# Early output-projection units split into three passes and spread across the attention steps

A Trainium2 kernel in raw Bass, reviewed for correctness before it was run.

## The reference

~~~python
import math
import jax, jax.numpy as jnp
from jax import lax
import numpy as np
D_MODEL = 1024
BATCH = 1
SEQ = 512
DEPTH = 2
DA_HEADS = 4
DA_QK = 64
DA_V = 2 * DA_QK
DA_WIDTH = DA_HEADS * DA_V
ROPE_DIM = DA_QK // 4
ROPE_THETA = 500000.0
Q_BLOCK = 128
SC_WIDTH = 256
SC_CONV = 3
S5_WIDTH = 256
S5_GROUP = 16
S5_GROUPS = S5_WIDTH // S5_GROUP
S5_STATE = 64
M2_HEADS = 4
M2_HEAD_DIM = 64
M2_WIDTH = M2_HEADS * M2_HEAD_DIM
M2_GROUPS = 2
M2_STATE = 128
M2_CONV = 4
M2_CHUNK = 128
M2_XBC = M2_WIDTH + 2 * M2_GROUPS * M2_STATE
D_MIX = DA_WIDTH + SC_WIDTH + S5_WIDTH + M2_WIDTH
OFF_Q = 0
OFF_K = OFF_Q + DA_WIDTH
OFF_V = OFF_K + DA_WIDTH
OFF_SC = OFF_V + DA_WIDTH
OFF_S5 = OFF_SC + 3 * SC_WIDTH
OFF_M2Z = OFF_S5 + S5_WIDTH
OFF_M2XBC = OFF_M2Z + M2_WIDTH
OFF_M2DT = OFF_M2XBC + M2_XBC
D_PROJ = OFF_M2DT + M2_HEADS
D_FF = 2816
FFN_CONV = 3
EPS = 1e-6
kernel_name = "hybrid_parallel_heads_diffattn_shortconv_s5_ssd"
def rmsnorm(x, g):
    xf = x.astype(jnp.float32)
    y = xf * lax.rsqrt(jnp.mean(xf * xf, axis=-1, keepdims=True) + EPS)
    return (y * g.astype(jnp.float32)).astype(x.dtype)
def causal_dwconv(x, w):
    k_w, ch = w.shape
    return lax.conv_general_dilated(
        x, w[:, None, :].astype(x.dtype), window_strides=(1,), padding=[(k_w - 1, 0)],
        dimension_numbers=('NWC', 'WIO', 'NWC'), feature_group_count=ch)
def rope_tables(seq):
    inv = 1.0 / (ROPE_THETA ** (jnp.arange(0, ROPE_DIM, 2, dtype=jnp.float32) / ROPE_DIM))
    ang = jnp.arange(seq, dtype=jnp.float32)[:, None] * inv[None, :]
    return jnp.cos(ang), jnp.sin(ang)
def partial_rope(x, cos, sin):
    xr = x[..., :ROPE_DIM].astype(jnp.float32)
    half = ROPE_DIM // 2
    x1, x2 = xr[..., :half], xr[..., half:]
    c = cos[:, None, None, :]
    s = sin[:, None, None, :]
    rot = jnp.concatenate([x1 * c - x2 * s, x1 * s + x2 * c], axis=-1).astype(x.dtype)
    return jnp.concatenate([rot, x[..., ROPE_DIM:]], axis=-1)
def diff_attention(q, k, v, lam, lambda_init, sub_g):
    bsz, seq, nh, _, d = q.shape
    nb = seq // Q_BLOCK
    scale = d ** -0.5
    qb = q.reshape(bsz, nb, Q_BLOCK, nh, 2, d).transpose(1, 0, 2, 3, 4, 5)
    kpos = jnp.arange(seq)
    def block(args):
        qi, i = args
        s = jnp.einsum('bqhcd,bkhcd->bhcqk', qi, k).astype(jnp.float32) * scale
        qpos = i * Q_BLOCK + jnp.arange(Q_BLOCK)
        s = jnp.where(kpos[None, :] <= qpos[:, None], s, -jnp.inf)
        p = jax.nn.softmax(s, axis=-1)
        a = p[:, :, 0] - lam * p[:, :, 1]
        return jnp.einsum('bhqk,bkhe->bqhe', a.astype(v.dtype), v)
    o = lax.map(block, (qb, jnp.arange(nb)))
    o = o.transpose(1, 0, 2, 3, 4).reshape(bsz, seq, nh, 2 * d)
    o = rmsnorm(o, sub_g) * (1.0 - lambda_init)
    return o.reshape(bsz, seq, nh * 2 * d)
def s5_mixer(u, lam_re, lam_im, log_dt, b_re, b_im, c_re, c_im, d_skip, w_glu, b_glu):
    bsz, seq, _ = u.shape
    f32 = jnp.float32
    uf = u.astype(f32).reshape(bsz, seq, S5_GROUPS, S5_GROUP)
    lam = lax.complex(lam_re.astype(f32), lam_im.astype(f32))
    dt = jnp.exp(log_dt.astype(f32))[:, None]
    lam_bar = jnp.exp(lam * dt)
    b = lax.complex(b_re.astype(f32), b_im.astype(f32))
    b_bar = ((lam_bar - 1.0) / lam)[..., None] * b
    bu = jnp.einsum('bsgh,gph->bsgp', uf.astype(jnp.complex64), b_bar)
    a = jnp.broadcast_to(lam_bar, bu.shape)
    def comb(e1, e2):
        a1, x1 = e1
        a2, x2 = e2
        return a2 * a1, a2 * x1 + x2
    _, xs = lax.associative_scan(comb, (a, bu), axis=1)
    c = lax.complex(c_re.astype(f32), c_im.astype(f32))
    y = jnp.einsum('bsgp,ghp->bsgh', xs, c).real \
        + d_skip.astype(f32).reshape(S5_GROUPS, S5_GROUP) * uf
    y = y.reshape(bsz, seq, S5_WIDTH)
    g = jax.nn.gelu(y)
    out = g * jax.nn.sigmoid(g @ w_glu.astype(f32) + b_glu.astype(f32))
    return out.astype(u.dtype)
def segsum(a):
    cs = jnp.cumsum(a, axis=-1)
    seg = cs[..., :, None] - cs[..., None, :]
    n = a.shape[-1]
    return jnp.where(jnp.tril(jnp.ones((n, n), dtype=bool)), seg, -jnp.inf)
def ssd_chunked(x, a, b, c):
    bsz, seq, nh, hp = x.shape
    ns = b.shape[-1]
    nc = seq // M2_CHUNK
    x = x.reshape(bsz, nc, M2_CHUNK, nh, hp)
    b = b.reshape(bsz, nc, M2_CHUNK, nh, ns)
    c = c.reshape(bsz, nc, M2_CHUNK, nh, ns)
    a = a.reshape(bsz, nc, M2_CHUNK, nh).transpose(0, 3, 1, 2)
    a_cs = jnp.cumsum(a, axis=-1)
    decay = jnp.exp(segsum(a))
    scores = jnp.einsum('bclhn,bcshn->bhcls', c, b) * decay
    y_diag = jnp.einsum('bhcls,bcshp->bclhp', scores, x)
    decay_states = jnp.exp(a_cs[..., -1:] - a_cs)
    states = jnp.einsum('bclhn,bhcl,bclhp->bchpn', b, decay_states, x)
    chunk_decay = jnp.exp(a_cs[..., -1])
    def step(h, inp):
        st, dec = inp
        return dec[..., None, None] * h + st, h
    h0 = jnp.zeros((bsz, nh, hp, ns), jnp.float32)
    _, h_in = lax.scan(step, h0, (states.transpose(1, 0, 2, 3, 4), chunk_decay.transpose(2, 0, 1)))
    h_in = h_in.transpose(1, 0, 2, 3, 4)
    y_off = jnp.einsum('bclhn,bchpn,bhcl->bclhp', c, h_in, jnp.exp(a_cs))
    return (y_diag + y_off).reshape(bsz, seq, nh, hp)
def mamba2_mixer(z, xbc, dt_raw, conv_w, conv_b, dt_bias, a_log, d_skip, norm_g):
    bsz, seq, _ = z.shape
    f32 = jnp.float32
    xbc = jax.nn.silu((causal_dwconv(xbc, conv_w) + conv_b.astype(xbc.dtype)).astype(f32))
    xs = xbc[..., :M2_WIDTH].reshape(bsz, seq, M2_HEADS, M2_HEAD_DIM)
    bm = xbc[..., M2_WIDTH:M2_WIDTH + M2_GROUPS * M2_STATE].reshape(bsz, seq, M2_GROUPS, M2_STATE)
    cm = xbc[..., M2_WIDTH + M2_GROUPS * M2_STATE:].reshape(bsz, seq, M2_GROUPS, M2_STATE)
    rep = M2_HEADS // M2_GROUPS
    bm = jnp.repeat(bm, rep, axis=2)
    cm = jnp.repeat(cm, rep, axis=2)
    dt = jax.nn.softplus(dt_raw.astype(f32) + dt_bias.astype(f32))
    a = -jnp.exp(a_log.astype(f32))
    y = ssd_chunked(xs * dt[..., None], a * dt, bm, cm)
    y = y + d_skip.astype(f32)[:, None] * xs
    y = y.reshape(bsz, seq, M2_WIDTH)
    y = rmsnorm(y * jax.nn.silu(z.astype(f32)), norm_g)
    return y.astype(z.dtype)
def setup_inputs(seed: int = 0) -> dict:
    key = jax.random.key(seed)
    ks = iter(jax.random.split(key, 48))
    f32 = jnp.float32
    def nrm(shape, scale):
        return jax.random.normal(next(ks), shape, f32) * scale
    L = DEPTH
    n = jnp.arange(S5_STATE, dtype=f32)
    m2_dt = jnp.exp(jax.random.uniform(next(ks), (L, M2_HEADS), f32, math.log(1e-3), math.log(1e-1)))
    return {
        "x": nrm((BATCH, SEQ, D_MODEL), 1.0),
        "ln1_g": 1.0 + nrm((L, D_MODEL), 0.02),
        "w_in": nrm((L, D_MODEL, D_PROJ), D_MODEL ** -0.5),
        "qk_norm_g": 1.0 + nrm((L, 2, DA_QK), 0.02),
        "da_lambda": nrm((L, 4, DA_QK), 0.1),
        "subln_g": 1.0 + nrm((L, DA_V), 0.02),
        "sc_conv_w": nrm((L, SC_CONV, SC_WIDTH), SC_CONV ** -0.5),
        "s5_lam_re": -0.5 + nrm((L, S5_GROUPS, S5_STATE), 0.01),
        "s5_lam_im": math.pi * n + nrm((L, S5_GROUPS, S5_STATE), 0.01),
        "s5_log_dt": jax.random.uniform(next(ks), (L, S5_GROUPS), f32, math.log(1e-3), math.log(1e-1)),
        "s5_b_re": nrm((L, S5_GROUPS, S5_STATE, S5_GROUP), (2 * S5_GROUP) ** -0.5),
        "s5_b_im": nrm((L, S5_GROUPS, S5_STATE, S5_GROUP), (2 * S5_GROUP) ** -0.5),
        "s5_c_re": nrm((L, S5_GROUPS, S5_GROUP, S5_STATE), (2 * S5_STATE) ** -0.5),
        "s5_c_im": nrm((L, S5_GROUPS, S5_GROUP, S5_STATE), (2 * S5_STATE) ** -0.5),
        "s5_d": nrm((L, S5_WIDTH), 1.0),
        "s5_w_glu": nrm((L, S5_WIDTH, S5_WIDTH), S5_WIDTH ** -0.5),
        "s5_b_glu": nrm((L, S5_WIDTH), 0.01),
        "m2_conv_w": nrm((L, M2_CONV, M2_XBC), M2_CONV ** -0.5),
        "m2_conv_b": nrm((L, M2_XBC), 0.01),
        "m2_dt_bias": m2_dt + jnp.log(-jnp.expm1(-m2_dt)),
        "m2_a_log": jnp.log(jax.random.uniform(next(ks), (L, M2_HEADS), f32, 1.0, 16.0)),
        "m2_d": 1.0 + nrm((L, M2_HEADS), 0.1),
        "m2_norm_g": 1.0 + nrm((L, M2_WIDTH), 0.02),
        "w_out": nrm((L, D_MIX, D_MODEL), D_MIX ** -0.5),
        "ln2_g": 1.0 + nrm((L, D_MODEL), 0.02),
        "ffn_w_gate": nrm((L, D_MODEL, D_FF), D_MODEL ** -0.5),
        "ffn_w_up": nrm((L, D_MODEL, D_FF), D_MODEL ** -0.5),
        "ffn_conv_w": nrm((L, FFN_CONV, D_FF), FFN_CONV ** -0.5),
        "ffn_w_down": nrm((L, D_FF, D_MODEL), D_FF ** -0.5),
    }
def reference(x, ln1_g, w_in, qk_norm_g, da_lambda, subln_g, sc_conv_w,
              s5_lam_re, s5_lam_im, s5_log_dt, s5_b_re, s5_b_im, s5_c_re, s5_c_im,
              s5_d, s5_w_glu, s5_b_glu, m2_conv_w, m2_conv_b, m2_dt_bias, m2_a_log,
              m2_d, m2_norm_g, w_out, ln2_g, ffn_w_gate, ffn_w_up, ffn_conv_w, ffn_w_down):
    bsz, seq, _ = x.shape
    cos, sin = rope_tables(seq)
    for l in range(DEPTH):
        h = rmsnorm(x, ln1_g[l])
        proj = h @ w_in[l]
        q = proj[..., OFF_Q:OFF_K].reshape(bsz, seq, DA_HEADS, 2, DA_QK)
        k = proj[..., OFF_K:OFF_V].reshape(bsz, seq, DA_HEADS, 2, DA_QK)
        v = proj[..., OFF_V:OFF_SC].reshape(bsz, seq, DA_HEADS, DA_V)
        q = partial_rope(rmsnorm(q, qk_norm_g[l, 0]), cos, sin)
        k = partial_rope(rmsnorm(k, qk_norm_g[l, 1]), cos, sin)
        lam_p = da_lambda[l].astype(jnp.float32)
        lambda_init = 0.8 - 0.6 * math.exp(-0.3 * l)
        lam = jnp.exp(jnp.sum(lam_p[0] * lam_p[1])) - jnp.exp(jnp.sum(lam_p[2] * lam_p[3])) + lambda_init
        o_a = diff_attention(q, k, v, lam, lambda_init, subln_g[l])
        sc_b = proj[..., OFF_SC:OFF_SC + SC_WIDTH]
        sc_c = proj[..., OFF_SC + SC_WIDTH:OFF_SC + 2 * SC_WIDTH]
        sc_h = proj[..., OFF_SC + 2 * SC_WIDTH:OFF_S5]
        o_b = sc_b * causal_dwconv(sc_c * sc_h, sc_conv_w[l])
        o_c = s5_mixer(proj[..., OFF_S5:OFF_M2Z], s5_lam_re[l], s5_lam_im[l], s5_log_dt[l],
                       s5_b_re[l], s5_b_im[l], s5_c_re[l], s5_c_im[l], s5_d[l],
                       s5_w_glu[l], s5_b_glu[l])
        o_d = mamba2_mixer(proj[..., OFF_M2Z:OFF_M2XBC], proj[..., OFF_M2XBC:OFF_M2DT],
                           proj[..., OFF_M2DT:D_PROJ], m2_conv_w[l], m2_conv_b[l],
                           m2_dt_bias[l], m2_a_log[l], m2_d[l], m2_norm_g[l])
        mixed = jnp.concatenate([o_a.astype(x.dtype), o_b.astype(x.dtype),
                                 o_c.astype(x.dtype), o_d.astype(x.dtype)], axis=-1)
        x = x + mixed @ w_out[l]
        h2 = rmsnorm(x, ln2_g[l])
        g = causal_dwconv(h2 @ ffn_w_gate[l], ffn_conv_w[l])
        x = x + (jax.nn.silu(g) * (h2 @ ffn_w_up[l])) @ ffn_w_down[l]
    return x
_drawn_inputs = setup_inputs
def setup_inputs(seed=0):
    import zlib
    import numpy as np
    out = dict(_drawn_inputs(seed))
    spreads = {}
    factors = {'qk_norm_g': 3.908,
     'subln_g': 4.395,
     's5_lam_re': 64.0,
     's5_lam_im': 40.824,
     's5_log_dt': 43.856,
     's5_b_re': 56.184,
     's5_b_im': 57.08,
     's5_c_re': 56.608,
     's5_c_im': 57.816,
     's5_b_glu': 64.0,
     'm2_conv_b': 8.0,
     'm2_d': 6.594,
     'm2_norm_g': 5.089,
     'ln2_g': 3.127}
    for name, (base, spread) in spreads.items():
        noise = np.random.default_rng([zlib.crc32(name.encode()), seed]).standard_normal(out[name].shape)
        drawn = base * np.exp(spread * noise) if base else spread * noise
        out[name] = __import__('jax').numpy.asarray(drawn.astype(out[name].dtype))
    for name, factor in factors.items():
        out[name] = (out[name] * factor).astype(out[name].dtype)
    return out
~~~

## The kernel before

This version passed the check below.

Parts that the change does not touch are left out, as marked.

~~~python
from contextlib import ExitStack
import numpy as np
import concourse.bass as bass
from concourse import mybir
F32 = mybir.dt.float32
F32R = mybir.dt.float32r
BF16 = mybir.dt.bfloat16
ALU = mybir.AluOpType
ACT = mybir.ActivationFunctionType
AX = mybir.AxisListType.X
L = 2
D, T, P = 1024, 512, 128
KD = D // P
NQ = T // P
HEADS, QK = 4, 64
ROPE = 16
ROT0, ROT1 = QK - ROPE, QK + ROPE
THETA = 500000.0
SJ, SH = 8, 32
M2H, M2P = 4, 64
FF, FHALF = 22, 11
MIXC, MIXA, MIXB, MIXD = 0, 2, 6, 8
MIXED = 10
KLATE, KEARLY = MIXB, MIXED - MIXB
STEPS = HEADS * NQ
CH, NC = 4, T // 4
BLOCKS = 3
GROUPS = -(-2 * SJ // BLOCKS)
BESIDE = [1, 5, 7, 9, 13, STEPS - 1]
GATES = 3
V_BANK = [0, 1, 6, 7]
HEAD_BANK = [0, 0, 2, 6]
WHOLE_MEAN = 5
EPS = 1e-6
NIN = 28
FINE, COARSE = 32, 16
NT = FINE + COARSE
NEG = -1e30
INV2PI = float(np.float32(1 / (2 * np.pi)))
ROUND = float(1.5 * 2**23)
C1 = 6.28125
C2 = float(np.float32(np.round((2 * np.pi - C1) * 2**21) / 2**21))
C3 = float(np.float32(2 * np.pi - C1 - C2))
PI_CAP = 3.1415925
CONSTS, _o = {}, 0
for _name, _n in [("ident", P), ("ones", P), ("tri", P), ("block", P), ("cap", P), ("pick", 4)]:
    CONSTS[_name] = slice(_o, _o + _n)
    _o += _n
NCONST = _o
PARAMS, _o = {}, 0
for _name, _n in [("g1", KD), ("g2", KD), ("qkg", 2), ("partg", 2), ("subg", 1), ("oneml", 1), ("scw", 6),
                  ("s5d", 2), ("bglu", 2), ("m2w", 24), ("m2b", 6),
                  ("dtb", M2H), ("alog", M2H), ("m2d", 2), ("m2g", 2), ("ffw", 3 * FF), ("wdt", KD * M2H)]:
    PARAMS[_name] = (_o, _n)
    _o += _n
NPAR = _o
PRE, _o = {}, 0
for _name, _n in [("dal", 4 * QK), ("linit", 1), ("mask", P)]:
    PRE[_name] = slice(_o, _o + _n)
    _o += _n
NPRE = _o
RATES = L * SJ
def build(nc, A):
    with ExitStack() as ctx:
# ... lines 65 to 73 left out
        def sem(name):
            return ctx.enter_context(nc.semaphore(name))
# ... lines 76 to 83 left out
        raw = sb("raw", [P, 2, FHALF * P])
        wh = sb("wh", [P, 2, FHALF * P], F32R)
        wl = sb("wl", [P, 2, FHALF * P], F32R)
        qk = sb("qk", [P, 8, T])
        v = sb("v", [P, NQ, HEADS * P])
# ... lines 89 to 94 left out
        G = sb("G", [P, 6, T])
# ... lines 96 to 104 left out
        b_chunk = [sb(f"s5_inputs{n}", [P, BLOCKS, P], at=offsets[t] + (p * FHALF * P + KD * P) * 4)
                   for n, (t, p) in enumerate((t, p) for t in ("raw", "wh", "wl") for p in range(2))]
        sE, rotc, rots, s5t = [sb(f"s5{n}", [P, T], at=offsets["ml"] + i * T * 4) for i, n in enumerate("efgh")]
        ex = [sb(f"ex{i}", [P, T], at=offsets[n] + (FHALF - 1) * T * 4) for i, n in enumerate(("mh", "ml"))]
# ... lines 109 to 158 left out
        bank = [ctx.enter_context(nc.psum_tensor(f"bank{b}", [P, T], F32)) for b in range(8)]
# ... lines 160 to 168 left out
        act_free = [sem(f"act_free{b}") for b in range(8)]
        unit_done, unit_out, resid = sem("unit_done"), sem("unit_out"), sem("resid")
        raw_full = [sem(f"raw_full{p}") for p in range(2)]
        wh_full, wh_free, wl_full = sem("wh_full"), sem("wh_free"), sem("wl_full")
        x_loaded = [sem(f"x_loaded{k}") for k in range(KD)]
        rates_loaded, lam_go, lam_exp, mask_ready = [sem(n) for n in ("rates_loaded", "lam_go", "lam_exp", "mask_ready")]
# ... lines 175 to 195 left out
        s5w_ready, s5w_read, s5im_ready, s5x_ready, s5x_read, s5_summed, y_ready, gelu_done, glu_full = [
            sem(n) for n in ("s5w_ready", "s5w_read", "s5im_ready", "s5x_ready", "s5x_read", "s5_summed",
                             "y_ready", "gelu_done", "glu_full")]
        em_full, em_high, mixed_ready = sem("em_full"), sem("em_high"), sem("mixed_ready")
        partner_in = [sem(f"partner_in{p}") for p in range(2)]
        sqk_ready, sqk_low, qk_rms, qk_done, v_ready = [
# ... lines 202 to 228 left out
        G_FIRST, G_IN, G_OE, G_OL, G_GU, G_DN = (A["w_first"], KD * P), (A["w_in"], KD * P), \
            (A["w_oe"], KEARLY * P), (A["w_ol"], KLATE * P), \
            (A["w_gu"], KD * P), (A["w_dn"], FHALF * P)
        UNITS = []
# ... lines 233 to 238 left out
        COLS = [group[1] for group, _, _ in UNITS]
# ... lines 240 to 243 left out
        def _(sp):
            def weights(g):
                (src, cols), l, i = UNITS[g]
                if g >= 2:
                    sp.wait_ge(wl_full, g - 1)
                s = g % (len(UNITS) // L) - 4
                if 16 <= s < 24:
# ... lines 251 to 291 left out
            for i in range(KD):
                sp.wait_ge(resid, L * 4 * KD - KD + i + 1)
                sp.dma_start(A["out"][:, i, :], x[:, i, :]).then_inc(out_done, 16)
            sp.wait_ge(out_done, 16 * KD)
        @blk.gpsimd
        def _(pool):
# ... lines 298 to 302 left out
            def low():
                g = next(unit)
                p, cols = g % 2, COLS[g]
                pool.wait_ge(wh_full, g + 1)
                if g >= 2:
                    pool.wait_ge(unit_done, g - 1)
                tt(wl[:, p, 0:cols], raw[:, p, 0:cols], wh[:, p, 0:cols].bitcast(F32),
                   ALU.subtract).then_inc(wl_full, 1)
            def after(i):
                own(i)
# ... lines 313 to 406 left out
        def _(pe):
# ... lines 408 to 411 left out
            number = iter(range(len(UNITS)))
            def claim(b, freed, k=1):
                if b in free_at:
                    pe.wait_ge(*free_at[b])
                if freed is xbc_silu:
                    raised(unit_out)
                free_at[b] = (freed, raised(freed, k))
            def unit(b, K, hi, lo, out, ready=None, within=None, each=None):
                g = next(number)
                p = g % 2
                assert b % 2 == p
                pe.wait_ge(wh_full, g + 1)
                claim(b, out)
                parts = [range(K)] if ready is None else [range(K - 1), [K - 1]]
                for part, ks in enumerate(parts):
# ... lines 427 to 437 left out
                    if ks[-1] == K - 1:
                        w.then_inc(wh_free, 1)
                    if within is not None:
                        within()
                    if part == 0:
                        pe.wait_ge(wl_full, g + 1)
                    for k in ks:
                        w = mm(bank[b][:, :], wl[:, p, k * P:(k + 1) * P], hi[:, k, :], start=False, stop=(k == K - 1))
                w.then_inc(unit_done, 1)
            def units(n, K, hi, lo, out, ready=None):
                for i in range(n):
# ... lines 449 to 482 left out
            def s5_kernels(l):
                pe.wait_ge(cf_ready, nth(cf_ready))
                claim(6, kernels_copied)
                for i in range(2):
                    for c in range(2):
# ... lines 488 to 491 left out
            def s5_windows(l, i):
                pe.wait_ge(kernels_copied, l + 1)
                claim(6, local_copied)
                by_time = bank[6][:, :].rearrange("p (j t o) -> p t j o", j=4, t=CH)
                for t in range(CH):
                    w = nc.tensor.transpose(by_time[:, t], kernels[:, i, t:t + CH, :].rearrange("p a b -> p (a b)"), ident)
                w.then_inc(act_bank[6], 1)
            def s5_in(l, i):
                pe.wait_ge(b_copied, GROUPS * (l + 1))
                pe.wait_ge(chunked[i], 16 * 16 * (l + 1))
                claim(2, s5x_ready)
                claim(3, dve_free[3])
                for c in range(2):
                    for j in range(4):
# ... lines 506 to 509 left out
            def s5_out(l, i):
                y = 6 + i
                claim(y, y_copied)
                pe.wait_ge(local_copied, 2 * l + i + 1)
                for j in range(4):
                    mm(bank[y][:, j * NC:(j + 1) * NC], local[i][:, j, :], u_chunks[:, 4 * i + j, :], start=(j == 0), stop=False)
                pe.wait_ge(states_ready, 2 * (l + 1))
                for c, (state, ready, read) in enumerate(((sE, s5x_ready, s5x_read), (s5im, s5im_ready, s5_summed))):
                    pe.wait_ge(ready, nth(ready))
                    for j in range(4):
                        w = mm(bank[y][:, j * NC + 1:(j + 1) * NC], c_state[c][:, 4 * i + j].rearrange("p a b -> p (a b)"),
                               state[:, j * NC:(j + 1) * NC - 1], start=False, stop=(c == 1 and j == 3))
                    w.then_inc(read, 1)
            def s5_glu():
                pe.wait_ge(gelu_done, nth(gelu_done, 2))
                for i in range(2):
                    claim(i, glu_full)
                    for k in range(2):
                        w = mm(bank[i][:, :], wglu[:, k, i * P:(i + 1) * P], u[:, k, :], start=(k == 0), stop=(k == 1))
                    w.then_inc(act_bank[i], 1)
            def m2_sums():
                pe.wait_ge(adt_ready, nth(adt_ready))
                claim(7, dve_free[7])
                mm(bank[7][:, 0:16], tri, adt, start=True, stop=True)
                mm(bank[7][:, 16:32], ones, adt, start=True, stop=True).then_inc(dve_bank[7], 1)
            def m2_turn(t):
                b = (4, 7)[t % 2]
                claim(b, dve_free[b])
                for i in range(4 if t < NQ - 1 else 2):
                    w = nc.tensor.transpose(bank[b][:, i * P:(i + 1) * P], xbc[:, i, t * P:(t + 1) * P], ident)
                w.then_inc(dve_bank[b], 1)
            def m2_states(t):
                pe.wait_ge(xbt_ready, nth(xbt_ready))
                if t % 2 == 0:
                    claim(5, dve_free[5])
                for g in range(2):
                    c = (2 * (t % 2) + g) * P
# ... lines 547 to 550 left out
            def m2_scores(g):
                claim(7, dve_free[7])
                for t in range(NQ):
                    c = slice(t * P, (t + 1) * P)
                    w = mm(bank[7][:, c], xbc[:, 2 + g, c], xbc[:, 4 + g, c], start=True, stop=True)
                w.then_inc(dve_bank[7], 1)
            def m2_decays(h):
                claim(4, m2_exp)
                for t in range(NQ):
                    c = slice(t * P, (t + 1) * P)
# ... lines 561 to 563 left out
            def m2_apply(i):
                pe.wait_ge(mix_ready, nth(mix_ready, 2))
                if i == 0:
                    pe.wait_ge(*free_at[7])
                    pe.wait_ge(*free_at[5])
                claim(5, yz_ready)
                heads = [(2 * i + e, slice(M2P * e, M2P * e + M2P), *m2buf[e]) for e in range(2)]
                for t in range(NQ):
# ... lines 572 to 578 left out
            def m2_norm():
                claim(7, act_free[7])
                for i in range(2):
                    pe.wait_ge(m2sq_ready, nth(m2sq_ready))
                    w = mm(bank[7][:, :], ones, xbc[:, 2 + i, :], start=(i == 0), stop=(i == 1))
                w.then_inc(act_bank[7], 1)
            def qk_mean(l, t):
                if t == WHOLE_MEAN:
                    pe.wait_ge(sqk_ready, 8 * l + t + 1)
                    claim(4, qk_done)
                    mm(bank[4][:, :], block1, G[:, 2, :], start=True, stop=True).then_inc(act_bank[4], 1)
                    return
                pe.wait_ge(sqk_low, nth(sqk_low))
                claim(4, qk_done)
                if t == 0:
                    pe.wait_ge(block_ready, 1)
                mm(bank[4][:, :], block_r[:, :], sq_high[:, :], start=True, stop=False)
                mm(bank[4][:, :], block_r[:, :], sq_low[:, :], start=False, stop=True).then_inc(act_bank[4], 1)
            def v_unit(l, j):
                g = next(number)
                p = g % 2
                pe.wait_ge(wh_full, g + 1)
                passes = ((xl, wh), (xh, wh), (xh, wl))
                for part, (x_part, w_part) in enumerate(passes):
                    if part == 2:
                        pe.wait_ge(wl_full, g + 1)
                    for t in (2, 3, 0, 1):
                        if j == part == 0:
                            claim(V_BANK[t], v_ready)
                        for k in range(2):
                            w = mm(bank[V_BANK[t]][:, :], x_part[:, 2 * j + k, t * P:(t + 1) * P],
                                   w_part[:, p, k * T:(k + 1) * T], start=(j == part == k == 0),
                                   stop=(j == NQ - 1 and part == 2 and k == 1))
                        if j == NQ - 1 and part == 2 and t != 1:
                            w.then_inc(act_bank[V_BANK[t]], 1)
                    if part == 1:
                        w.then_inc(wh_free, 1)
                    if part == 2:
                        w.then_inc(unit_done, 1)
            def token_norm():
                claim(4, token_ready)
                for t in range(NQ):
                    w = mm(bank[4][:, t:t + 1], rbc[:, t * P:(t + 1) * P], ident[:, 0:1], start=True, stop=True)
                w.then_inc(act_bank[4], 1)
            def scores(n):
# ... lines 624 to 627 left out
                last = slice(q * P, (q + 1) * P)
                for b in banks:
                    claim(b, exp_done)
                if q:
                    for c, b in enumerate(banks):
                        mm(bank[b][:, 0:q * P], qs[c], qk[rows[c], 2 * h + 1, 0:q * P], start=True, stop=True)
                for c, b in enumerate(banks):
                    mm(bank[b][:, last], qs[c], qk[rows[c], 2 * h + 1, last], start=True, stop=False)
                for b in banks:
                    mm(bank[b][:, last], cbf[:, 0, :], cbf[:, 1, :], start=False, stop=True).then_inc(dve_bank[b], 1)
            def turn(n):
                pe.wait_ge(probs_ready, nth(probs_ready))
                claim(4, probs_turned)
                for k in range(n % NQ + 1):
                    w = nc.tensor.transpose(bank[4][:, k * P:(k + 1) * P], G[:, 2 * (n % 2), k * P:(k + 1) * P], ident)
                w.then_inc(act_bank[4], 1)
            def attend(l, n):
                h, q = n // NQ, n % NQ
                if n == 0:
                    pe.wait_ge(qk_done, 8 * (l + 1))
                if q == 0:
                    claim(5, head_copied)
                pe.wait_ge(probs_turned, nth(probs_turned))
                for k in range(q + 1):
                    w = mm(bank[5][:, q * P:(q + 1) * P], v[:, k, h * P:(h + 1) * P],
                           G[:, 4 + n % 2, k * P:(k + 1) * P], start=(k == 0), stop=(k == q))
                if q == NQ - 1:
                    w.then_inc(dve_bank[5], 1)
            def head_sum(b):
                pe.wait_ge(osq_ready, nth(osq_ready))
                claim(b, head_ln)
                mm(bank[b][:, :], ones, pad[:, 0, 4:4 + T], start=True, stop=True).then_inc(act_bank[b], 1)
            early_hi, early_lo = mh[:, MIXB:MIXED, :], ml[:, MIXB:MIXED, :]
            for l in range(L):
                if l == 0:
                    unit(0, KD, xh, xl, unit_out, xk_ready, each=first_square)
                else:
                    unit(0, KD, xh, xl, unit_out, xk_ready)
                    rms_sum()
                unit(1, KD, xh, xl, unit_out)
                dt_rows()
                if l == 0:
                    pe.wait_ge(cst_loaded, 16)
                def beside(s):
                    if s == 6:
                        m2_sums()
                    if s in (5, 6, 7, 8, 9):
                        s5_inputs(l, (0, 1, 2, 4, 5)[s - 5])
                    if s == 16:
                        s5_out(l, 0)
                        s5_in(l, 1)
                    if s == 9:
                        m2_decays(0)
                        m2_scores(0)
                    if s == 10:
                        s5_windows(l, 0)
                for s in range(2, NIN):
                    if s >= NIN - NQ:
                        v_unit(l, s - (NIN - NQ))
                    else:
                        unit(unit_bank(s), KD, xh, xl, xbc_silu if 2 <= s <= 7 else unit_out,
                             within=lambda: beside(s - 1))
                    if s == 2:
                        dt_turn()
                    if s == 8:
                        s5_inputs(l, 3)
                    if s == 7:
# ... lines 695 to 701 left out
                        m2_states(0)
                        m2_states(1)
                    if s == 10:
                        m2_states(2)
                        s5_kernels(l)
                    if s == 11:
                        m2_decays(1)
                        s5_windows(l, 1)
                        s5_in(l, 0)
                    if s == 12:
                        m2_apply(0)
                        m2_decays(2)
                        m2_scores(1)
                    if s == 13:
                        m2_decays(3)
                    if s == 15:
                        m2_apply(1)
                    if s == 16:
                        m2_norm()
                    if 17 <= s <= 24:
                        qk_mean(l, s - 17)
                    if s == 25:
                        token_norm()
                    if s == 22:
                        s5_out(l, 1)
                beside(NIN - 1)
                pe.wait_ge(qk_done, 8 * (l + 1))
                pe.wait_ge(mask_ready, 1)
                scores(0)
                scores(1)
                for n in range(STEPS):
                    if n + 2 < STEPS:
                        scores(n + 2)
                    if n == BESIDE[-1]:
                        unit(1, KEARLY, early_hi, early_lo, resid)
                    turn(n)
                    if n == GATES:
                        s5_glu()
                    if n == BESIDE[0]:
                        pe.wait_ge(mixed_ready, nth(mixed_ready, KEARLY))
                    if n in BESIDE[:-1]:
                        unit(BESIDE.index(n) % 2, KEARLY, early_hi, early_lo, resid)
                    if n == 1:
                        pe.wait_ge(v_ready, HEADS * (l + 1))
                    if n:
                        attend(l, n - 1)
                    if n > NQ and n % NQ == 2:
                        head_sum(HEAD_BANK[n // NQ - 1])
                attend(l, STEPS - 1)
                unit(0, KEARLY, early_hi, early_lo, resid)
                head_sum(HEAD_BANK[HEADS - 1])
                unit(1, KEARLY, early_hi, early_lo, resid)
                units(8, KLATE, mh, ml, resid, mixed_ready)
                unit(0, KD, xh, xl, unit_out, xk_ready)
                rms_sum()
                unit(1, KD, xh, xl, unit_out)
                units(2 * FHALF - 2, KD, xh, xl, unit_out)
                units(8, FHALF, mh, ml, resid, hid_ready)
                units(2 * FHALF, KD, xh, xl, unit_out)
                units(8, FHALF, mh, ml, resid, hid_ready)
        @blk.scalar
        def _(act):
            fn = nc.scalar.activation
            nth = counter()
            unit = iter(range(len(UNITS)))
            normed = iter(range(KD * (2 * L)))
            def flat(ap):
                return ap.rearrange("p a b -> p (a b)")
            def prep(n=1):
                for _ in range(n):
                    g = next(unit)
                    p, cols = g % 2, COLS[g]
                    act.wait_ge(raw_full[p], 16 * (g // 2 + 1))
                    if g >= 2:
                        act.wait_ge(wh_free, g - 1)
                    fn(wh[:, p, 0:cols], raw[:, p, 0:cols], ACT.Copy).then_inc(wh_full, 1)
            def norm_tile(l, k, gain, arrived=None):
                n, p = next(normed), k % 2
                if arrived is None:
                    act.wait_ge(resid, nth(resid))
                else:
                    act.wait_ge(arrived[k], 16)
# ... lines 784 to 817 left out
            for l in range(L):
# ... lines 819 to 837 left out
                def s5_copy(i):
                    for k, (out, b) in enumerate(((sD, 2), (sB, 3))):
                        act.wait_ge(s5_scanned, nth(s5_scanned))
                        if i and k == 0:
                            act.wait_ge(s5w_read, 2 * l + i)
                        fn(out[:, :], bank[b][:, :], ACT.Copy).then_inc(s5w_ready, 1)
# ... lines 844 to 855 left out
                def v_copy(t):
                    if t == 1:
                        act.wait_ge(unit_done, l * (len(UNITS) // L) + NIN)
                    else:
                        act.wait_ge(act_bank[V_BANK[t]], nth(act_bank[V_BANK[t]]))
                    fn(v[:, t, :], bank[V_BANK[t]][:, :], ACT.Copy, scale=token_rms[:, t:t + 1]).then_inc(v_ready, 1)
                for s in range(1, NIN):
# ... lines 863 to 881 left out
                    if s == 8:
# ... lines 883 to 885 left out
                        fn(s16[:, 7, :], s16[:, 5, :], ACT.Exp).then_inc(decay_exp, 1)
                    if l == 0 and s == 9:
                        act.wait_ge(lam_go, 1)
                        fn(lam2[:, :, :], lam2[:, :, :], ACT.Exp).then_inc(lam_exp, 1)
# ... lines 890 to 929 left out
                def head_square():
                    act.wait_ge(head_copied, nth(head_copied))
                    fn(pad[:, 0, 4:4 + T], ssum[:, :], ACT.Square).then_inc(osq_ready, 1)
                def head_log(b):
                    act.wait_ge(act_bank[b], nth(act_bank[b]))
                    fn(rbc[:, :], bank[b][:, :], ACT.Ln, scale=1.0 / P, bias=eps).then_inc(head_ln, 1)
                def head_rms(h):
                    act.wait_ge(head_ln, l * HEADS + h + 1)
                    fn(rbc[:, :], rbc[:, :], ACT.Exp, scale=-0.5).then_inc(onorm_done, 1)
                act.wait_ge(token_ready, l + 1)
                v_copy(2)
                v_copy(3)
                exps(0)
                v_copy(0)
                v_copy(1)
                for n in range(STEPS):
                    if n + 1 < STEPS:
                        exps(n + 1)
                    if n > NQ and n % NQ == 3:
                        head_rms(n // NQ - 1)
                    act.wait_ge(act_bank[4], nth(act_bank[4]))
                    w = (n % NQ + 1) * P
                    fn(G[:, 4 + n % 2, 0:w], bank[4][:, 0:w], ACT.Copy).then_inc(probs_turned, 1)
                    if n == GATES:
                        for i, gate in enumerate((sA, sB)):
                            act.wait_ge(act_bank[i], nth(act_bank[i]))
                            fn(gate[:, :], bank[i][:, :], ACT.Sigmoid, bias=par_of(l, "bglu", i)).then_inc(glu_full, 1)
                        ln_exp_tables()
                    if n == GATES + 1:
                        for i, gated in enumerate((sC, sD)):
                            emit(MIXC + i, gated[:, :])
                    if n > NQ and n % NQ == 1:
                        head_square()
                    if n - 1 in BESIDE:
                        prep()
                    if n > NQ and n % NQ == 2:
                        head_log(HEAD_BANK[n // NQ - 1])
                    if n > NQ and n % NQ == 0:
                        emit(MIXA + n // NQ - 2, ssum[:, :])
                emit(MIXA + HEADS - 2, ssum[:, :])
                prep()
                head_square()
                prep()
                head_log(HEAD_BANK[HEADS - 1])
                head_rms(HEADS - 1)
                emit(MIXA + HEADS - 1, ssum[:, :])
                prep()
                nth(resid, KD)
                for k in range(KD):
                    norm_tile(l, k, "g2")
                    prep()
                prep()
                rms()
                def ffn_tile(i, first):
                    if not first:
                        prep()
                    act.wait_ge(g_ready, nth(g_ready))
                    fn(G[:, 1, :], G[:, 0, :], ACT.Silu).then_inc(g_silu, 1)
                    prep()
                    act.wait_ge(h_ready, nth(h_ready))
                    fn(mh[:, i, :], G[:, 3, :], ACT.Copy).then_inc(h_high, 1)
                for half in range(2):
                    for i in range(FHALF):
                        ffn_tile(i, half == 0 and i == 0)
                        if half == 0 and i == 7 and l + 1 < L:
                            phase_sines(l + 1)
                    if half == 0:
                        prep(KD)
                nth(resid, KD)
                if l + 1 < L:
                    for k in range(KD):
# ... lines 1001 to 1005 left out
        def _(dve):
# ... lines 1007 to 1010 left out
            MUL, ADD, SUB = ALU.mult, ALU.add, ALU.subtract
# ... lines 1012 to 1028 left out
            def scaled(out, b, order="p t -> p t", **sizes):
                dve.wait_ge(unit_done, nth(unit_done))
                tt(out, bank[b][:, :].rearrange(order, **sizes), rbc[:, :].rearrange(order, **sizes), MUL).then_inc(unit_out, 1)
                return outs(unit_out)
# ... lines 1033 to 1047 left out
            def emit_low(tile, buf):
                dve.wait_ge(em_high, nth(em_high))
                tt(ml[:, tile, :], buf, mh[:, tile, :].bitcast(F32), SUB).then_inc(mixed_ready, 1)
            def residual(o, p):
                dve.wait_ge(unit_done, nth(unit_done))
                tt(x[:, o, :], x[:, o, :], bank[p][:, :], ADD).then_inc(resid, 1)
            def finish_x(l, gain):
                after(nc.vector.memset(ssum[:, :], 0.0))
                residual(0, 0)
                for k in range(KD - 1):
                    residual(k + 1, 1 - k % 2)
                    norm_tile(l, k, gain, sums(sq_free))
                norm_tile(l, KD - 1, gain, sums(sq_free))
# ... lines 1061 to 1110 left out
            def s5_angles():
# ... lines 1112 to 1126 left out
                own(tt(flat(thl), flat(th), thh[:, :].bitcast(F32), SUB))
            def s5_phases(l, part):
                ph, kk, lo = [flat(t[:]) for t in phases[l]]
                shape, js = [P, SJ, NT], slice(l * SJ, (l + 1) * SJ)
                st3 = rates[:, 3 * RATES:3 * RATES + NT].unsqueeze(1).broadcast_to(shape)
                dve.wait_ge(dve_own, owned())
                if part == 0:
                    own(tt(phases[l][0][:], thh[:, js].bitcast(F32).unsqueeze(2).broadcast_to(shape), st3, MUL))
                if part == 1:
                    own(tt(phases[l][2][:], flat(thl)[:, js].unsqueeze(2).broadcast_to(shape), st3, MUL))
                if part == 2:
                    own(tt(kk, ph, lo, ADD))
                if part == 3:
                    own(ts(kk, kk, INV2PI, ROUND, MUL, ADD))
                if part == 4:
                    own(ts(kk, kk, ROUND, None, SUB))
                if 5 <= part <= 7:
                    own(stt(ph, kk, -(C1, C2, C3)[part - 5], ph, MUL, ADD))
                if part == 8:
# ... lines 1146 to 1157 left out
            def s5_values(l):
# ... lines 1159 to 1163 left out
                N, M, A_, B_, C_, D_ = [t[:, l] for t in (nre, nim, a, b, c, d)]
# ... lines 1165 to 1196 left out
            a5, c5, e5 = [t[:, :] for t in (sA, sE, sE)]
            def s5_rotate(l, j, part):
                cs, sn = [t[:, :] for t in tab[j]]
                re, im = bank[2][:, :], bank[3][:, :]
# ... lines 1201 to 1335 left out
            def head_out(l, h):
                if h:
                    dve.wait_ge(mixed_ready, l * MIXED + MIXED - HEADS + h)
                dve.wait_ge(dve_bank[5], nth(dve_bank[5]))
                copy(ssum[:, :], bank[5][:, :]).then_inc(head_copied, 1)
# ... lines 1341 to 1367 left out
            for l in range(L):
# ... lines 1369 to 1372 left out
                for s in range(2, NIN):
# ... lines 1374 to 1384 left out
                    if s == 4:
                        m2_steps()
                    if l == 0 and s == 10:
                        lambda_factors()
                    if s == 6:
# ... lines 1390 to 1393 left out
                    if s == 8:
                        m2_weights()
                        m2_turned(0)
                        m2_turned(1)
                    if l == 0 and s == 8:
                        dve.wait_ge(cst_loaded, 16)
                        copy(cbf[:, 0, :], ident)
# ... lines 1401 to 1432 left out
                        emit_low(MIXB + s % 2, G[:, 4 + s % 2, :])
                    if s == 15:
                        s5_back(l, 0)
                        nc.vector.memset(partner[0], 0.0)
                        nc.vector.memset(partner[1], 0.0)
                        dve.wait_ge(yz_ready, 2 * (l + 1))
                        own(copy(bank[5][:, :], sinT))
                    if 16 <= s <= 23:
                        scaled(G[:, s % 2, :], s % 2)
                    if s == 16:
                        dve.wait_ge(m2_rms, nth(m2_rms))
                        for i in range(2):
                            stt(v[:, i, :], xbc[:, i, :], par_of(l, "m2g", i), z[:, 0, :],
                                MUL, MUL).then_inc(em_full, 1)
                    if 17 <= s <= 24:
                        qk_finish(l, s - 17)
                    if s == 23:
                        for i in range(2):
                            emit_low(MIXD + i, v[:, i, :])
                    if s >= NIN - NQ:
                        nth(unit_done)
                    if 17 <= s <= 18:
                        s5_rotate(l, 1, s - 17)
                    if 19 <= s <= 20:
                        s5_scan(l, 1, [s - 19])
                    if s == 21:
                        s5_back(l, 1)
                    if s in (21, 25):
                        s5_finish(l, (s - 21) // 4)
                maxima(0)
                maxima(1)
                combine(l, 0)
                for n in range(STEPS):
                    if n - 1 in BESIDE:
                        residual(BESIDE.index(n - 1), BESIDE.index(n - 1) % 2)
                    if n + 1 < STEPS:
                        combine(l, n + 1)
                    if n + 2 < STEPS:
                        maxima(n + 2)
                    if n == GATES:
                        for i, (gate, gated) in enumerate(((sA, sC), (sB, sD))):
                            dve.wait_ge(glu_full, nth(glu_full))
                            tt(gated[:, :].rearrange("p (c t) -> p t c", t=CH),
                               *[k.rearrange("p (t c) -> p t c", t=CH) for k in (gate[:, :], u[:, i, :])],
                               MUL).then_inc(em_full, 1)
                    if n == GATES + 1:
                        for i, gated in enumerate((sC, sD)):
                            emit_low(MIXC + i, gated[:, :])
                    if n > NQ and n % NQ == 0:
                        emit_low(MIXA + n // NQ - 2, ssum[:, :])
                    if n >= NQ and n % NQ == 0:
                        head_out(l, n // NQ - 1)
                    if n > NQ and n % NQ == 3:
                        head_emit(l, n // NQ - 1)
                emit_low(MIXA + HEADS - 2, ssum[:, :])
                residual(KD - 3, 1)
                head_out(l, HEADS - 1)
                residual(KD - 2, 0)
                head_emit(l, HEADS - 1)
                emit_low(MIXA + HEADS - 1, ssum[:, :])
                residual(KD - 1, 1)
                dve.wait_ge(mixed_ready, MIXED * (l + 1))
                finish_x(l, "g2")
                dve.wait_ge(rms_ready, 2 * l + 2)
                for i in range(FHALF):
                    ffn_tile(l, 0, i)
                    if l + 1 < L:
                        if 1 <= i <= 5:
                            for part in range(2 * i - 2, min(2 * i, 9)):
                                s5_phases(l + 1, part)
                        if i == 8:
                            s5_values(l + 1)
                for o in range(KD):
                    residual(o, o % 2)
                for i in range(FHALF):
                    ffn_tile(l, 1, i)
                if l + 1 < L:
                    parameters(l + 1)
                    finish_x(l + 1, "g1")
                else:
                    for o in range(KD):
                        residual(o, o % 2)
PAIRS = [d for i in range(ROPE // 2) for d in (i, i + ROPE // 2)]
PLAIN = list(range(ROPE, QK))
QK_ROWS = [(0, d) for d in PLAIN + PAIRS] + [(1, d) for d in PAIRS + PLAIN]
def constants():
    c = np.zeros((P, NCONST), np.float32)
    r = np.arange(P)
    c[:, CONSTS["ident"]] = np.eye(P)
# ... lines 1522 to 1535 left out
def layout(inp):
    def units(w, first_k=0, K=None):
        K = w.shape[1] // P if K is None else K
# ... lines 1539 to 1604 left out
    return {
        "x": inp["x"].reshape(T, KD, P).transpose(2, 1, 0), "par": par, "pre": pre, "rates": rates, "cst": constant, "rotary": rotary,
        "w_first": w_first, "w_in": np.ascontiguousarray(w_in[:, 2:]),
        "w_oe": units(mixed, KLATE, KEARLY), "w_ol": units(mixed, 0, KLATE),
        "w_gu": gu, "w_dn": dn, "bmat": bmat, "cmat": cmat, "wglu": wglu,
    }
def kernel(**inputs):
# ... lines 1612 to 1616 left out
    A = {k[3:]: nc.dram_tensor(k, a.shape, mybir.dt.from_np(a.dtype), kind="ExternalInput").ap()
         for k, a in arrays.items()}
    A["out"] = nc.dram_tensor("out_x", (P, KD, T), F32, kind="ExternalOutput").ap()
# ... lines 1620 to 1623 left out
~~~

## The change

Five of the eight early output-projection units used to run whole at the first five steps listed in `BESIDE`. The new version cuts each into its three split-precision passes and issues one pass per attention step, from step 1 to step 15, so that TensorE has a small, even amount of extra work in every step. `early_pass` keeps one accumulation open in bank 0 or 1 across three steps. ScalarE's weight preparation and VectorE's residual additions move to a matching every-third-step schedule, with one more residual after the loop.

~~~diff
--- before.py
+++ after.py
@@ -25,9 +25,9 @@
 STEPS = HEADS * NQ
 CH, NC = 4, T // 4
 BLOCKS = 3
 GROUPS = -(-2 * SJ // BLOCKS)
-BESIDE = [1, 5, 7, 9, 13, STEPS - 1]
+SPREAD = 5
 GATES = 3
 V_BANK = [0, 1, 6, 7]
 HEAD_BANK = [0, 0, 2, 6]
 WHOLE_MEAN = 5
@@ -657,8 +657,26 @@
                 pe.wait_ge(osq_ready, nth(osq_ready))
                 claim(b, head_ln)
                 mm(bank[b][:, :], ones, pad[:, 0, 4:4 + T], start=True, stop=True).then_inc(act_bank[b], 1)
             early_hi, early_lo = mh[:, MIXB:MIXED, :], ml[:, MIXB:MIXED, :]
+            spread_unit = [0]
+            def early_pass(n):
+                b, part = (n // 3) % 2, n % 3
+                if part == 0:
+                    spread_unit[0] = next(number)
+                    pe.wait_ge(wh_full, spread_unit[0] + 1)
+                    claim(b, resid)
+                g = spread_unit[0]
+                p = g % 2
+                if part == 2:
+                    pe.wait_ge(wl_full, g + 1)
+                for k in range(KEARLY):
+                    w = mm(bank[b][:, :], (wh, wh, wl)[part][:, p, k * P:(k + 1) * P], (early_lo, early_hi, early_hi)[part][:, k, :],
+                           start=(part == k == 0), stop=(part == 2 and k == KEARLY - 1))
+                if part == 1:
+                    w.then_inc(wh_free, 1)
+                if part == 2:
+                    w.then_inc(unit_done, 1)
             for l in range(L):
                 if l == 0:
                     unit(0, KD, xh, xl, unit_out, xk_ready, each=first_square)
                 else:
@@ -731,17 +749,17 @@
                 scores(1)
                 for n in range(STEPS):
                     if n + 2 < STEPS:
                         scores(n + 2)
-                    if n == BESIDE[-1]:
+                    if n == 1:
+                        pe.wait_ge(mixed_ready, nth(mixed_ready, KEARLY))
+                    if 1 <= n <= 3 * SPREAD:
+                        early_pass(n - 1)
+                    if n == STEPS - 1:
                         unit(1, KEARLY, early_hi, early_lo, resid)
                     turn(n)
                     if n == GATES:
                         s5_glu()
-                    if n == BESIDE[0]:
-                        pe.wait_ge(mixed_ready, nth(mixed_ready, KEARLY))
-                    if n in BESIDE[:-1]:
-                        unit(BESIDE.index(n) % 2, KEARLY, early_hi, early_lo, resid)
                     if n == 1:
                         pe.wait_ge(v_ready, HEADS * (l + 1))
                     if n:
                         attend(l, n - 1)
@@ -959,9 +977,9 @@
                         for i, gated in enumerate((sC, sD)):
                             emit(MIXC + i, gated[:, :])
                     if n > NQ and n % NQ == 1:
                         head_square()
-                    if n - 1 in BESIDE:
+                    if n >= 3 and n % 3 == 0:
                         prep()
                     if n > NQ and n % NQ == 2:
                         head_log(HEAD_BANK[n // NQ - 1])
                     if n > NQ and n % NQ == 0:
@@ -1462,10 +1480,10 @@
                 maxima(0)
                 maxima(1)
                 combine(l, 0)
                 for n in range(STEPS):
-                    if n - 1 in BESIDE:
-                        residual(BESIDE.index(n - 1), BESIDE.index(n - 1) % 2)
+                    if n >= 4 and n % 3 == 1:
+                        residual(n // 3 - 1, (n // 3 - 1) % 2)
                     if n + 1 < STEPS:
                         combine(l, n + 1)
                     if n + 2 < STEPS:
                         maxima(n + 2)
@@ -1484,8 +1502,9 @@
                         head_out(l, n // NQ - 1)
                     if n > NQ and n % NQ == 3:
                         head_emit(l, n // NQ - 1)
                 emit_low(MIXA + HEADS - 2, ssum[:, :])
+                residual(KD - 4, 0)
                 residual(KD - 3, 1)
                 head_out(l, HEADS - 1)
                 residual(KD - 2, 0)
                 head_emit(l, HEADS - 1)
~~~

## The check

The check is the build for the chip, then a run in the instruction-level simulator with its race detector on. The run must end, and the outputs must be finite and agree with the reference within bounds. The ways it can end:

A. it passes
B. a data race: two accesses to the same memory (SBUF, PSUM or DRAM) that nothing orders, a PSUM bank conflict among them
C. a semaphore race: a wait that different increments can meet, or an increment or clear that is not ordered with a wait and can change what the wait sees
D. deadlock or hang: instructions wait on each other for ever, whether the build finds the cycle, the simulator stops, or the run times out
E. NaN or inf turns up in an output or on the way
F. wrong values: finite, but they differ from the reference by more than the check allows
G. a read of memory that was never written or still holds another tile's data, or an access out of bounds
H. the build refuses the kernel: no space, an operand or instruction that the hardware rules do not allow, or a check of the builder such as low-precision accumulation
I. the chip stops the program with an error

## The review, before the run

**Schedule after the change.** With u = (n-1)//3 and bank u%2, the units occupy these steps:
- unit 0, bank 0, n=1–3
- unit 1, bank 1, n=4–6
- unit 2, bank 0, n=7–9
- unit 3, bank 1, n=10–12
- unit 4, bank 0, n=13–15

`unit(1, ...)` at n=15 and two units after the loop complete the eight.

**Counts.**
- Residuals: n=4, 7, 10, 13 give o=0..3, and the tail gives `KD - 4` to `KD - 1`. That is eight, with banks alternating 0,1 in the order of the units.
- Preps in the loop: n=3, 6, 9, 12, 15, five as before.
- `wh_free` is raised after part 1, the last read of `wh`. `unit_done` is raised after part 2, the last read of `wl`. Both remain one per unit, in unit order.

**Open accumulation groups.** `start=(part == k == 0)` marks only the first matmul and `stop` only the last. Between passes PE writes bank 4 (`turn`), bank 5 (`attend`) and the score banks. `head_sum` uses bank 0 at n=6 and n=10, which fall between units 0/2 and 2/4. No other group clears an open one. Safe.

**Operands.** The passes are `(wh, early_lo)`, `(wh, early_hi)`, `(wl, early_hi)`, the same three products as `unit`. The `mixed_ready` wait now stands before the first pass at n=1. The four early tiles are finished by s=23, so it is met. The late tiles written during attention are indices 0–5 and do not touch `MIXB:MIXED`.

**Bank 0 between unit 0 and the S5 gate.** This place deserves the least trust. `GATES` is still 3.

PE at n=1 runs `claim(b, resid)` for bank 0, which leaves `free_at[0] = (resid, R+1)`. In layer 0, R is 0, because only `residual` raises `resid` and none has run. At n=3 PE issues part 2 of unit 0, then `turn(3)`, then `s5_glu()`. Its first `claim(i, glu_full)` with i=0 executes `pe.wait_ge(*free_at[b])`, that is, `resid >= 1`.

The increment must come from `residual(0, 0)` on VectorE. The new condition is `if n >= 4 and n % 3 == 1`, so VectorE reaches it at n=4. Before that, at n=3, VectorE executes `if n == GATES:` with `dve.wait_ge(glu_full, nth(glu_full))`.

`glu_full` is raised by ScalarE's two Sigmoid activations at n=3. The first waits on `act_bank[0]`, which the gate matmuls in `s5_glu` raise. Those matmuls stand behind PE's wait on `resid`.

The ring is closed:
- PE waits for `resid` from VectorE at step 4.
- VectorE at step 3 waits for `glu_full` from ScalarE.
- ScalarE at step 3 waits for `act_bank[0]` from PE.

Each engine runs its stream in order, so none can pass its wait. In the old version unit 0 was complete at n=1 and `n - 1 in BESIDE` put its residual at n=2, ahead of the gate wait. That ordering is lost.

No earlier increment opens the ring. `glu_full` comes only from those Sigmoids. The earlier `act_bank[0]` signal from the V projection is already consumed by `v_copy(0)`. `wl_full` for part 2 concerns only weights and does not matter here.

**Other claims checked.**
- Unit 1's claim at n=4 would wait on `glu_full` for bank 1, which is fine without the ring.
- Unit 2 at n=7 waits for `head_ln`, raised by ScalarE at n=6. Unit 4 at n=13 waits for the one raised at n=10. Both are fine.
- `head_sum(0)` at n=10 waits for the third residual, which VectorE runs at the start of n=10. Fine.
- The post-loop `unit(0, ...)` waits for `residual(KD - 4, 0)`, which depends on nothing later. Fine.

**Races and numerics.** Before the stall, every new access sits behind the same semaphores as before. The passes accumulate the same products in fp32.

Chances: A 2%, B 1%, C 1%, D 94%, E 0.5%, F 0.5%, G 0.5%, H 0.5%, I 0%.

Forecast: D

## The result

The version deadlocked.

~~~text
DeadlockException: Deadlock detected!
simulate(): machine quiescent with 48 timeline(s) still parked — deadlock:
  core 0 I-10534: parked on SemWait { wait: SyncWait { sync_type: semaphore, id: 211, ant_name: Some("glu_full"), wait_mode: sem_ge_imm, wait_value: Some(1), wait_reg: None }, receive_overhead_ns: 7 }
  core 0 I-10536: parked on DeviceAcquire { device: Engine { engine: DVE, component: WAIT_STAGE }, role: OTHER, parts: DeviceParts { mask: 65535, mode: 0 } }
  core 0 I-10538: parked on DeviceAcquire { device: Engine { engine: DVE, component: WAIT_STAGE }, role: OTHER, parts: DeviceParts { mask: 65535, mode: 0 } }
  core 0 I-10540: parked on DeviceAcquire { device: Engine { engine: DVE, component: WAIT_STAGE }, role: OTHER, parts: DeviceParts { mask: 65535, mode: 0 } }
  core 0 I-10542: parked on DeviceAcquire { device: Engine { engine: DVE, component: WAIT_STAGE }, role: OTHER, parts: DeviceParts { mask: 65535, mode: 0 } }
  core 0 I-10544: parked on DeviceAcquire { device: Engine { engine: DVE, component: WAIT_STAGE }, role: OTHER, parts: DeviceParts { mask: 65535, mode: 0 } }
  core 0 I-10546: parked on DeviceAcquire { device: Engine { engine: DVE, component: WAIT_STAGE }, role: OTHER, parts: DeviceParts { mask: 65535, mode: 0 } }
  core 0 I-10548: parked on DeviceAcquire { device: Engine { engine: DVE, component: WAIT_STAGE }, role: OTHER, parts: DeviceParts { mask: 65535, mode: 0 } }
  core 0 I-10550: parked on DeviceAcquire { device: Engine { engine: DVE, component: WAIT_STAGE }, role: OTHER, parts: DeviceParts { mask: 65535, mode: 0 } }
  core 0 I-10558: parked on DeviceAcquire { device: Engine { engine: DVE, component: ISSUE_QUEUE }, role: OTHER, parts: DeviceParts { mask: 65535, mode: 0 } }
  core 0 I-2702: parked on DeviceAcquire { device: Engine { engine: PE, component: WAIT_STAGE }, role: OTHER, parts: DeviceParts { mask: 65535, mode: 0 } }
  core 0 I-2702: parked on SemWait { wait: SyncWait { sync_type: semaphore, id: 134, ant_name: Some("resid"), wait_mode: sem_ge_imm, wait_value: Some(1), wait_reg: None }, receive_overhead_ns: 29 }
  core 0 I-2703: parked on DeviceAcquire { device: Engine { engine: PE, component: WAIT_STAGE }, role: OTHER, parts: DeviceParts { mask: 65535, mode: 0 } }
  core 0 I-2705: parked on DeviceAcquire { device: Engine { engine: PE, component: WAIT_STAGE }, role: OTHER, parts: DeviceParts { mask: 65535, mode: 0 } }
  core 0 I-2706: parked on DeviceAcquire { device: Engine { engine: PE, component: WAIT_STAGE }, role: OTHER, parts: Device
~~~

## The repair

A later version passed the same check. Against the failing version:

~~~diff
--- before.py
+++ after.py
@@ -1475,41 +1475,40 @@
                         s5_scan(l, 1, [s - 19])
                     if s == 21:
                         s5_back(l, 1)
                     if s in (21, 25):
                         s5_finish(l, (s - 21) // 4)
                 maxima(0)
                 maxima(1)
                 combine(l, 0)
                 for n in range(STEPS):
-                    if n >= 4 and n % 3 == 1:
-                        residual(n // 3 - 1, (n // 3 - 1) % 2)
                     if n + 1 < STEPS:
                         combine(l, n + 1)
                     if n + 2 < STEPS:
                         maxima(n + 2)
+                    if n >= 3 and n % 3 == 0:
+                        residual(n // 3 - 1, (n // 3 - 1) % 2)
                     if n == GATES:
                         for i, (gate, gated) in enumerate(((sA, sC), (sB, sD))):
                             dve.wait_ge(glu_full, nth(glu_full))
                             tt(gated[:, :].rearrange("p (c t) -> p t c", t=CH),
                                *[k.rearrange("p (t c) -> p t c", t=CH) for k in (gate[:, :], u[:, i, :])],
                                MUL).then_inc(em_full, 1)
                     if n == GATES + 1:
                         for i, gated in enumerate((sC, sD)):
                             emit_low(MIXC + i, gated[:, :])
                     if n > NQ and n % NQ == 0:
                         emit_low(MIXA + n // NQ - 2, ssum[:, :])
                     if n >= NQ and n % NQ == 0:
                         head_out(l, n // NQ - 1)
                     if n > NQ and n % NQ == 3:
                         head_emit(l, n // NQ - 1)
                 emit_low(MIXA + HEADS - 2, ssum[:, :])
-                residual(KD - 4, 0)
                 residual(KD - 3, 1)
                 head_out(l, HEADS - 1)
                 residual(KD - 2, 0)
                 head_emit(l, HEADS - 1)
                 emit_low(MIXA + HEADS - 1, ssum[:, :])
                 residual(KD - 1, 1)
                 dve.wait_ge(mixed_ready, MIXED * (l + 1))
                 finish_x(l, "g2")
                 dve.wait_ge(rms_ready, 2 * l + 2)
~~~

## Which parts matter

Each of these was run through the same check:

- only the part of the repair at lines 1484 to 1485 (from `if n >= 4 and n % 3 == 1:`) of the failing version: deadlocked, as before
- only the part of the repair at lines 1490 to 1490 (from `if n == GATES:`) of the failing version: deadlocked, as before
- only the part of the repair at lines 1506 to 1506 (from `residual(KD - 4, 0)`) of the failing version: deadlocked, as before
- the repair without its part at lines 1484 to 1485 (from `if n >= 4 and n % 3 == 1:`) of the failing version: deadlocked, as before
- the repair without its part at lines 1490 to 1490 (from `if n == GATES:`) of the failing version: deadlocked, as before
- the repair without its part at lines 1506 to 1506 (from `residual(KD - 4, 0)`) of the failing version: failed with a data race ("PsumBankConflict: PSUM bank conflict (core 0): DVE READ(bank0) and the earlier PE WRITE(bank0) both use PSUM bank 0, partitions 0-31, and nothing orders them: the earlier instruction is PE instruction #1119 and engine DVE is only synchronized with PE instructions through #1107. Two engines may not access one 2048-byte PSUM bank within the same 32-partition quadrant at the same time, reads included and whether or not their bytes overlap (here partitions 0-127 on PE and 0-127 on DVE): the bank is one single-ported RAM per partition and the hardware does no")

## Why

**The fault.** VectorE adds unit 0's result only at step 4, by `if n >= 4 and n % 3 == 1:`. The gate at step 3 needs that addition first, because unit 0 and the gate share bank 0.

Code order on each engine at layer 0:

- **PE.** At n=1, `early_pass(0)` runs `claim(b, resid)` with b=0. No `residual` has run yet, so the bank's release becomes `resid >= 1`. Part 2 ends unit 0 at n=3 and raises `unit_done`. Then come `turn(3)` and `s5_glu()`, whose first `claim(i, glu_full)` has i=0 and runs `pe.wait_ge(*free_at[b])`, that is `resid >= 1`. The gate matmuls and their `act_bank[0]` increment stand behind that wait.
- **ScalarE.** At n=3 it waits for `act_bank[0]` before the Sigmoid that raises `glu_full`.
- **VectorE.** At n=3 it runs `dve.wait_ge(glu_full, nth(glu_full))`, here `>= 1`. Its `residual(0, 0)`, the holder of `resid`, comes in the next trip.

So PE waits for VectorE, VectorE for ScalarE, and ScalarE for PE. The message shows two of these waits with the values counted above: `glu_full` with `wait_value: Some(1)` and `resid` with `wait_value: Some(1)`. The other DVE and PE lines printed are parked on the engines' own wait stage or issue queue. The printed list is cut off and shows no ScalarE wait, so that link comes from the code.

The old version ran unit 0 whole at n=1 and its residual at n=2, ahead of the gate.

**The repair.** The line inserted at 1490, `if n >= 3 and n % 3 == 0:`, puts `residual(0, 0)` at step 3 in front of the gate wait. It needs `unit_done` of unit 0, which PE raises in step 3 before `s5_glu`, so the ring is gone. This is a cure, since the order itself changes.

The two deletions keep the total at eight residuals for the eight early units of a layer: n=3, 6, 9, 12, 15 give five, and the tail gives three. The runs show that all three parts are needed:

- Deleting lines 1484–1485 alone, or line 1506 alone, deadlocked. Neither puts a residual before the gate.
- The repair without 1490 deadlocked for the same reason by the code: no residual is left in the loop.
- Adding 1490 alone, or keeping 1484–1485 in the repair, also deadlocked. By the code this is a different ring. `residual(0, 0)` runs again at n=4 and waits for unit 1, which PE finishes at n=6. PE must first pass `turn(5)`, whose `probs_ready` is taken here to come from `combine(l, 5)` (its body is not printed), and VectorE runs that later in n=4. No trace of these runs is shown.
- Keeping 1506 gave `PsumBankConflict` on bank 0. By the count there are then nine residuals. `residual(KD - 4, 0)` takes the `unit_done` of the bank 1 unit issued at n=15 and reads bank 0, while PE may already be writing the next unit there.

The PE passes and the ScalarE `prep` schedule are unchanged in the version that passed, so they did not need to change.

**Not settled.** No run shows whether the new line must stand after `combine` and `maxima`, or whether moving only the first residual would be enough. The instruction numbers in the messages are not tied to trips here.

## On a chip

The chip would hang as well: each engine runs its own stream and the three waits can never be met in any timing. This rests on the code and on the Trainium skill's "Debugging Trainium Hangs", which gives an unsatisfiable set of semaphore waits as a cause of kernel hangs; no chip run is shown.

## The review in hindsight

The review was right and named the ring of which the tool then printed two waits. The deciding step was to follow bank 0 past the changed function into an unchanged one. It read `claim(i, glu_full)` in `s5_glu` as the next claim after `claim(b, resid)`, and so as a wait for `resid >= 1`. It then placed `residual(0, 0)` on VectorE at n=4 and the `glu_full` wait at n=3. The value it worked out, with R as 0 in layer 0, matches the printed `wait_value: Some(1)`.

It also compared with the old schedule: "In the old version unit 0 was complete at n=1 and `n - 1 in BESIDE` put its residual at n=2, ahead of the gate wait." That explains why `GATES = 3` was safe before and not after.

The count of eight residuals was correct and did not reassure it. The total was right and the position was wrong. The later version that passed keeps `early_pass` and the `prep` steps as they were, which agrees with the review's findings on those.

## What to carry to other kernels

When work in a PSUM bank is moved to later steps, list every claim on that bank in order, including claims in code the change leaves alone, and check that each release is issued before any wait that depends on the next claim. Equal counts of increments and waits do not show this; the position in each engine's stream does. When a drain step is moved, remove its old copies in the same edit: the runs here deadlocked or hit a PSUM bank conflict when an extra residual shifted the pairing of `unit_done` with banks.
